# A change to a kernel

A Trainium2 kernel in Tile for eight cores. Each change is traced through the code before it is run; then its result is given, and at the end why.

## The inputs

From the reference program:

~~~python
D_MODEL = 1024
BATCH = 1
SEQ = 256
DEPTH = 2
D_MIX = D_MODEL
D_A = D_MIX // 4
H_A = 4
HD_A = D_A // H_A
CHUNK = 128
D_B = D_MIX // 2
H_B = 4
DH_B = D_B // (2 * H_B)
D_C = D_MIX // 4
G_C = 4
GD_C = D_C // G_C
POOL_WINDOWS = (2, 4, 8, 16)
D_IN = 2 * D_A + 3 * D_B + D_C
Q_BLOCK = 128
NUM_BUCKETS = 32
MAX_EXACT = NUM_BUCKETS // 2
MAX_DISTANCE = 128
D_FF = 2816
N_EXPERTS = 8
TOP_K = 2
D_FF_EXPERT = 3584
N_DENSE = (DEPTH + 1) // 2
N_MOE = DEPTH // 2
ALPHA = (2 * DEPTH) ** 0.25
BETA = (8 * DEPTH) ** -0.25
EPS = 1e-5
kernel_name = "hybrid_gmlp_diffattn_pool_moe_deepnorm"
F32 = jnp.float32
_drawn_inputs = setup_float32
def setup_float32(seed: int = 0) -> dict:
    key = jax.random.key(0)
    ks = jax.random.split(key, 24)
    nrm = lambda k, shape, sc: jax.random.normal(k, shape, F32) * sc
    return {
        "x": nrm(ks[0], (BATCH, SEQ, D_MODEL), 1.0),
        "w_in": nrm(ks[1], (DEPTH, D_MODEL, D_IN), D_MODEL ** -0.5),
        "w_out": nrm(ks[2], (DEPTH, D_MIX, D_MODEL), BETA * D_MIX ** -0.5),
        "gmlp_ws": nrm(ks[3], (DEPTH, H_A, CHUNK, CHUNK), CHUNK ** -0.5),
        "gmlp_bs": 1.0 + nrm(ks[4], (DEPTH, H_A, CHUNK), 0.02),
        "lam_q1": nrm(ks[5], (DEPTH, DH_B), 0.1),
        "lam_k1": nrm(ks[6], (DEPTH, DH_B), 0.1),
        "lam_q2": nrm(ks[7], (DEPTH, DH_B), 0.1),
        "lam_k2": nrm(ks[8], (DEPTH, DH_B), 0.1),
        "diff_subln_g": 1.0 + nrm(ks[9], (DEPTH, 2 * DH_B), 0.02),
        "rel_bias": nrm(ks[10], (NUM_BUCKETS, H_B), 0.5),
        "pool_w": nrm(ks[11], (DEPTH, G_C, GD_C, GD_C), GD_C ** -0.5),
        "pool_scale": 1.0 + nrm(ks[12], (DEPTH, D_C), 0.1),
        "ln1_g": 1.0 + nrm(ks[13], (DEPTH, D_MODEL), 0.02),
        "ln1_b": nrm(ks[14], (DEPTH, D_MODEL), 0.02),
        "ln2_g": 1.0 + nrm(ks[15], (DEPTH, D_MODEL), 0.02),
        "ln2_b": nrm(ks[16], (DEPTH, D_MODEL), 0.02),
        "ffn_w1": nrm(ks[17], (N_DENSE, D_MODEL, D_FF), D_MODEL ** -0.5),
        "ffn_w3": nrm(ks[18], (N_DENSE, D_MODEL, D_FF), D_MODEL ** -0.5),
        "ffn_w2": nrm(ks[19], (N_DENSE, D_FF, D_MODEL), BETA * D_FF ** -0.5),
        "router_w": nrm(ks[20], (N_MOE, D_MODEL, N_EXPERTS), D_MODEL ** -0.5),
        "moe_w1": nrm(ks[21], (N_MOE, N_EXPERTS, D_MODEL, D_FF_EXPERT), D_MODEL ** -0.5),
        "moe_w3": nrm(ks[22], (N_MOE, N_EXPERTS, D_MODEL, D_FF_EXPERT), D_MODEL ** -0.5),
        "moe_w2": nrm(ks[23], (N_MOE, N_EXPERTS, D_FF_EXPERT, D_MODEL), BETA * D_FF_EXPERT ** -0.5),
    }
def setup_float32(seed=0):
    import zlib
    import numpy as np
    out = dict(_drawn_inputs(seed))
    spreads = {}
    factors = {'gmlp_bs': 26.165, 'lam_q1': 2.706, 'diff_subln_g': 7.128, 'pool_scale': 3.912}
    for name, (base, spread) in spreads.items():
        noise = np.random.default_rng([zlib.crc32(name.encode()), seed]).standard_normal(out[name].shape)
        drawn = base * np.exp(spread * noise) if base else spread * noise
        out[name] = __import__('jax').numpy.asarray(drawn.astype(out[name].dtype))
    for name, factor in factors.items():
        out[name] = (out[name] * factor).astype(out[name].dtype)
    return out
def setup_inputs():
    return {k: jnp.asarray(v).astype(jnp.bfloat16) for k, v in setup_float32(0).items()}
~~~

## The kernel

This version passes the check below.

~~~python
import math
import numpy as np
import ml_dtypes
from concourse import mybir, bass
BF = mybir.dt.bfloat16
F32 = mybir.dt.float32
U32 = mybir.dt.uint32
I32 = mybir.dt.int32
ACT = mybir.ActivationFunctionType
ALU = mybir.AluOpType
AX = mybir.AxisListType
ALPHA = 4.0 ** 0.25
EPS = 1e-5
NEG = -1e30
ALL8 = ("core_a", "core_b", "hbm")
HEAD = ("core_a", "core_b")
GROUPS = [list(range(8))]
PUMP = (0, 4, 11, 4, 10, 4, 99)
def input_shard_spec():
    return {
        "gmlp_ws": (None, HEAD, None, None),
        "gmlp_bs": (None, HEAD, None),
        "rel_bias": (None, HEAD),
        "pool_w": (None, HEAD, None, None),
        "pool_scale": (None, HEAD),
        "ffn_w1": (None, None, ALL8),
        "ffn_w3": (None, None, ALL8),
        "ffn_w2": (None, ALL8, None),
        "moe_w1": (None, None, None, ALL8),
        "moe_w3": (None, None, None, ALL8),
        "moe_w2": (None, None, ALL8, None),
    }
def _bucket(d):
    if d < 16:
        return d
    v = 16 + int(math.log(np.float32(d) / 16) / math.log(128 / 16) * 16)
    return min(v, 31)
def _tables():
    cst = np.zeros((128, 7, 128), np.float32)
    cst[:, 0] = np.eye(128)
    cst[:, 1] = np.eye(128)[::-1]
    cst[:, 2] = 1.0 / 1024
    cst[:, 3] = 1.0 / 128
    cst[:, 4] = np.triu(np.ones((128, 128)), 1)
    cst[:, 5] = 1.0
    cst[:8, 6, 0:8] = np.triu(np.ones((8, 8)), 1)
    cst[:8, 6, 8:16] = np.eye(8)
    oh = np.zeros((2, 33, 2, 256), np.float32)
    for c in range(2):
        for j in range(256):
            d = 127 - j
            oh[c, _bucket(d) if d >= 0 else 32, 0, j] = 1
            d = 255 - j
            oh[c, _bucket(d) if c == 1 else 32, 1, j] = 1
    pm = np.zeros((8, 128, 2, 128), np.float32)
    for pid in range(8):
        h, c = divmod(pid, 2)
        w = (2, 4, 8, 16)[h]
        for t in range(128):
            tg = t + 128 * c
            cnt = min(tg + 1, w)
            for sg in range(tg - cnt + 1, tg + 1):
                if sg >= 128 * c:
                    pm[pid, sg - 128 * c, 0, t] += 1.0 / cnt
                else:
                    pm[pid, sg, 1, t] += 1.0 / cnt
            pm[pid, t, 0, t] -= 1.0
    b = ml_dtypes.bfloat16
    return cst.astype(b), oh.astype(b), pm.astype(b)
def kernel(tc, ins, outs):
    nc = tc.nc
    out = outs[0]
    V, S, T, G, Q = nc.vector, nc.scalar, nc.tensor, nc.gpsimd, nc.sync
    cst_np, oh_np, pm_np = _tables()
    cst_d = nc.inline_tensor(cst_np, "cst_tab")
    oh_d = nc.inline_tensor(oh_np, "oh_tab")
    pm_d = nc.inline_tensor(pm_np, "pm_tab")
    pid = nc.partition_id()
    hh = pid // 2
    cc_ = pid % 2
    from contextlib import ExitStack
    st = ExitStack()
    with st:
        wp = st.enter_context(tc.sbuf_pool(name="wp", bufs=1))
        sp = st.enter_context(tc.sbuf_pool(name="sp", bufs=1))
        EW = 7168 + 4096
        mega = wp.tile([128, 8, EW], BF, name="mega")
        def carve(e, lo, n, pat, **kw):
            return mega[:, e, lo:lo + n].rearrange(pat, **kw)
        early = [0]
        def E(shape, dt=BF):
            n = int(np.prod(shape[1:])) * (2 if dt == F32 else 1)
            lo = early[0]
            early[0] = lo + (n + 15) // 16 * 16
            assert early[0] <= EW
            a = mega[0:shape[0], 7, lo:lo + n]
            if dt == F32:
                a = a.bitcast(F32)
            names = "bcdefg"[:len(shape) - 1]
            return a.rearrange(f"p ({' '.join(names)}) -> p {' '.join(names)}", **dict(zip(names, shape[1:]))) if len(shape) > 2 else a
        wi = [carve(5, 0, 4608, "p (k n) -> p k n", k=8), carve(6, 3072, 4608, "p (k n) -> p k n", k=8)]
        f1 = carve(5, 4608, 2816, "p (k n) -> p k n", k=8)
        f3 = carve(5, 7424, 2816, "p (k n) -> p k n", k=8)
        f2 = carve(6, 0, 3072, "p (k n) -> p k n", k=3)
        wo1 = wp.tile([128, 2, 1024], BF, name="wo1")
        wo = [carve(6, 7680, 2048, "p (k n) -> p k n", k=2), wo1[:]]
        cst = wp.tile([128, 7, 128], BF, name="cst")
        S.dma_start(out=cst[:], in_=cst_d[:, :, :])
        ident, anti, o1024, o128, tri, ones, tri8 = (cst[:, i, :] for i in range(7))
        rel = wp.tile([33, 1], BF, name="rel")
        V.memset(rel[32:33, :], NEG)
        S.dma_start(out=rel[0:32, :], in_=ins["rel_bias"][:, :])
        oh = E([33, 512], BF)
        S.dma_start(out=oh[:], in_=oh_d[bass.ds(cc_, 1), :, :, :].rearrange("o p a b -> (o p) (a b)"))
        x_own = E([128, 1024], BF)
        Q.dma_start(out=x_own[:], in_=ins["x"][0, bass.ds(cc_ * 128, 128), :])
        x_oth = E([128, 1024], BF)
        Q.dma_start(out=x_oth[:], in_=ins["x"][0, bass.ds(128 - cc_ * 128, 128), :])
        GRP = ((0, 128, 512), (128, 128, 1024), (512, 64, 256), (448, 64, 0), (256, 128, 1536), (384, 64, 2048))
        def load_wi(l, lo, hi):
            src = ins["w_in"][l, :, :].rearrange("(k p) n -> p k n", p=128)
            return [Q.dma_start(out=wi[l][:, :, off:off + n], in_=src[:, :, bass.ds(hh * n + base, n)]) for off, n, base in GRP[lo:hi]]
        load_wi(0, 0, 4)
        held = load_wi(0, 4, 6)
        lnrow = E([66, 128], BF)
        for i, n in enumerate(("ln1_g", "ln1_b", "ln2_g", "ln2_b")):
            S.dma_start(out=lnrow[16 * i:16 * i + 16, :], in_=ins[n][:, :].rearrange("l (k p) -> (l k) p", p=128))
        S.dma_start(out=lnrow[64:66, :], in_=ins["diff_subln_g"][:, :])
        lamt = E([1, 4, 128], BF)
        for i, n in enumerate(("lam_q1", "lam_k1", "lam_q2", "lam_k2")):
            G.dma_start(out=lamt[:, i, :], in_=ins[n][:, :].rearrange("l d -> (l d)").rearrange("(o n) -> o n", o=1))
        wsn = E([128, 2, 128], BF)
        S.dma_start(out=wsn[:], in_=ins["gmlp_ws"][:, 0, :, :].rearrange("l t s -> t l s"))
        bsr = E([1, 2, 128], BF)
        G.dma_start(out=bsr[:], in_=ins["gmlp_bs"][:, :, :].rearrange("l o t -> o l t"))
        pm = E([128, 2, 128], BF)
        G.dma_start(out=pm[:], in_=pm_d[bass.ds(pid, 1), :, :, :].rearrange("o p a b -> (o p) a b"))
        pw = E([64, 2, 64], BF)
        G.dma_start(out=pw[:], in_=ins["pool_w"][:, 0, :, :].rearrange("l c d -> c l d"))
        psr = wp.tile([128, 2], BF, name="psr")
        G.dma_start(out=psr[64:128, :], in_=ins["pool_scale"][:, :].rearrange("l d -> d l"))
        def load_wo(l):
            w = ins["w_out"][l, :, :]
            held.append(Q.dma_start(out=wo[l][0:64, 0, :], in_=w[bass.ds(hh * 64, 64), :]))
            held.append(Q.dma_start(out=wo[l][64:128, 0, :], in_=w[bass.ds(hh * 64 + 768, 64), :]))
            held.append(Q.dma_start(out=wo[l][:, 1, :], in_=w[bass.ds(hh * 128 + 256, 128), :]))
        x_tok = E([32, 1024], BF)
        for c in range(2):
            held.append(Q.dma_start(out=x_tok[16 * c:16 * c + 16, :], in_=ins["x"][0, bass.ds(pid * 16 + 128 * c, 16), :]))
        load_wo(0)
        held.append(Q.dma_start(out=f1, in_=ins["ffn_w1"][0, :, :].rearrange("(k p) n -> p k n", p=128)))
        held.append(Q.dma_start(out=f3, in_=ins["ffn_w3"][0, :, :].rearrange("(k p) n -> p k n", p=128)))
        held.append(Q.dma_start(out=f2[:, 0:2, :], in_=ins["ffn_w2"][0, 0:256, :].rearrange("(k p) n -> p k n", p=128)))
        held.append(Q.dma_start(out=f2[0:96, 2, :], in_=ins["ffn_w2"][0, 256:352, :]))
        rw = wp.tile([128, 8, 8], BF, name="rw")
        held.append(Q.dma_start(out=rw[:], in_=ins["router_w"][0, :, :].rearrange("(k p) n -> p k n", p=128)))
        dinfo = mybir.DependencyInfo(mybir.DependencyClass.Sync, mybir.DependencyReason.DATA)
        pending = []
        issued = []
        def pump(n, after=None):
            for i in range(min(n, len(pending))):
                d = pending.pop(0)()
                if after is not None and i < 4:
                    tc.add_manual_dep(d.ins, after.ins.name, dinfo, reason="pace")
                if len(issued) >= 4:
                    tc.add_manual_dep(d.ins, issued[-4].ins.name, dinfo, reason="pace")
                issued.append(d)
        def later(out, in_):
            pending.append(lambda: Q.dma_start(out=out, in_=in_))
        def load_moe(e):
            w13 = carve(e, 0, 7168, "p (k j n) -> p k j n", k=8, j=2)
            for j, n in enumerate(("moe_w1", "moe_w3")):
                src = ins[n][0, e, :, :].rearrange("(k p) n -> p k n", p=128)
                for k in range(0, 8, 4):
                    later(w13[:, k:k + 4, j, :], src[:, k:k + 4, :])
            w2 = mega[:, e, 7168:EW].rearrange("p (k n) -> p k n", k=4)
            later(w2[64:128, 0, :], ins["moe_w2"][0, e, 0:64, :])
            src = ins["moe_w2"][0, e, 64:448, :].rearrange("(k p) n -> p k n", p=128)
            later(w2[:, 3, :], src[:, 2, :])
            later(w2[:, 1:3, :], src[:, 0:2, :])
        src = ins["w_in"][1, :, :].rearrange("(k p) n -> p k n", p=128)
        for off, n, base in (GRP[0], GRP[2], GRP[1], GRP[3]) + GRP[4:]:
            later(wi[1][:, :, off:off + n], src[:, :, bass.ds(hh * n + base, n)])
        src = ins["w_out"][1, :, :]
        later(wo[1][0:64, 0, :], src[bass.ds(hh * 64, 64), :])
        later(wo[1][64:128, 0, :], src[bass.ds(hh * 64 + 768, 64), :])
        later(wo[1][:, 1, :], src[bass.ds(hh * 128 + 256, 128), :])
        for e in range(8):
            load_moe(e)
        burst = iter(PUMP)
        pump(next(burst))
        held += issued
        ps1 = ExitStack()
        pp = ps1.enter_context(tc.psum_pool(name="pp", bufs=2))
        def P(shape, dt=F32, tag="a"):
            return pp.tile(shape, dt, name=f"ps_{tag}", tag=tag)
        onesr = E([1, 128], BF)
        V.memset(onesr[:], 1.0)
        onesf = E([1, 128], F32)
        V.memset(onesf[:], 1.0)
        epst = wp.tile([128, 1], F32, name="epst")
        V.memset(epst[:], EPS)
        junk = wp.tile([1, 8], F32, name="junk")
        nosync = mybir.DependencyInfo(mybir.DependencyClass.NoSync, mybir.DependencyReason.DATA)
        ORDER = {mybir.EngineType.PE, mybir.EngineType.Activation, mybir.EngineType.DVE}
        LI = [0.8 - 0.6 * math.exp(-0.3 * l) for l in range(2)]
        def rsqrt(o, i, bias=None, scale=1.0):
            S.activation(o, i, ACT.Ln, bias=epst[0:o.shape[0]] if bias is None else bias, scale=scale)
            S.activation(o, o, ACT.Exp, scale=-0.5)
        def warm(f, x):
            if f == ACT.Ln:
                S.preload_act_table_set("natural_log_exp_and_others")
                return
            S.activation(junk[0:1, 0:1], x, f, bias=epst[0:1], scale=0.0)
        def silu(t, a):
            S.activation(t, a, ACT.Silu)
        lexp = wp.tile([1, 4], F32, name="lexp")
        nlam = wp.tile([128, 2], F32, name="nlam")
        prm = wp.tile([128, 66], F32, name="prm")
        gq = wp.tile([128, 2], F32, name="gq")
        prm4 = prm[:, 0:64].rearrange("p (n l k) -> p n l k", n=4, l=2)
        psc = wp.tile([128, 2], F32, name="psc")
        wsT = E([128, 2, 128], BF)
        resid = sp.tile([128, 8, 2, 16], F32, name="resid0", tag="xf")
        lneg = wp.tile([1, 2], F32, name="lneg")
        bt = E([128, 2, 128])
        bvec = E([1, 512], BF)
        xT = sp.tile([128, 8, 256], BF, name="xT", tag="xT")
        def turn_x(b, xt):
            for half in range(2):
                pt = P([128, 4, 128], BF, "t")
                for k in range(4):
                    T.transpose(pt[:, k, :], xt[:, (half * 4 + k) * 128:(half * 4 + k + 1) * 128], ident)
                (S.copy if b and half else V.tensor_copy)(out=xT[:, half * 4:half * 4 + 4, b * 128:b * 128 + 128], in_=pt[:])
        def bias_table():
            pb = P([1, 512], F32, "a")
            T.matmul(pb[:], lhsT=rel[:], rhs=oh[:], start=True, stop=True)
            V.tensor_copy(out=bvec[:], in_=pb[:])
            for i in range(2):
                row = bvec[0:1, i * 256:i * 256 + 128]
                d = Q.dma_start(out=bt[:, i, :], in_=bass.AP(row.tensor, row.offset, [list(row.ap[0]), [1, 128], [1, 128]]))
            for h in held:
                tc.add_manual_dep(h.ins, d.ins.name, nosync, reason="bias first")
        lsum = wp.tile([1, 4], F32, name="lsum")
        def lam_sums():
            lprod = E([1, 2, 128], F32)
            V.tensor_tensor(lprod[:], lamt[:, 0::2, :], lamt[:, 1::2, :], ALU.mult)
            V.tensor_reduce(out=lsum[:], in_=lprod[:].rearrange("o a (l d) -> o (a l) d", l=2), axis=AX.X, op=ALU.add)
        def lam_final():
            V.tensor_tensor(lneg[:], lexp[:, 2:4], lexp[:, 0:2], ALU.subtract)
            for l in range(2):
                V.tensor_scalar(lneg[:, l:l + 1], lneg[:, l:l + 1], -LI[l], None, ALU.add)
            plam = P([128, 2], F32, "b")
            T.matmul(plam[:], lhsT=onesf[:], rhs=lneg[:], start=True, stop=True)
            V.tensor_copy(out=nlam[:], in_=plam[:])
        def params():
            pln = P([128, 66], BF, "b")
            T.transpose(pln[:], lnrow[:], ident[0:66, 0:66])
            pws = P([128, 2, 128], BF, "b")
            for l in range(2):
                T.transpose(pws[:, l, :], wsn[:, l, :], ident)
            V.tensor_copy(out=wsT[:], in_=pws[:])
            for l in range(2):
                G.affine_select(out=wsT[:, l, :], in_=wsT[:, l, :], pattern=[[1, 128]], compare_op=ALU.is_ge, fill=0.0, base=0, channel_multiplier=-1)
            V.tensor_copy(out=prm[:], in_=pln[:])
            for l in range(2):
                V.tensor_scalar(gq[:, l:l + 1], prm[:, 64 + l:65 + l], 1.0 - LI[l], None, ALU.mult)
            V.tensor_copy(out=psc[64:128, :], in_=psr[64:128, :])
        zero = carve(5, 10240, 512, "p (o n) -> p (o n)", o=1)
        V.memset(zero, 0.0)
        def busy(n, x=None):
            pj = P([128, 512], F32, "p")
            for _ in range(n):
                if x is None:
                    T.matmul(pj[:], lhsT=ident, rhs=cst[:, 0:4, :].rearrange("p a b -> p (a b)"), start=True, stop=True)
                else:
                    T.matmul(pj[:], lhsT=x[:, 0:128], rhs=x, start=True, stop=True)
        def turn_tok():
            ptc = P([128, 8, 2, 16], BF, "t")
            for k in range(8):
                T.transpose(ptc[:, k, :, :].rearrange("p c t -> p (c t)"), x_tok[:, k * 128:k * 128 + 128], ident[0:32, 0:32])
            S.copy(out=resid[:], in_=ptc[:])
        def allgather(src, dst, pat):
            n = src.shape[-1] // 2
            with tc.collective(replica_groups=GROUPS, shared_outs=[dst], sems=1) as cc:
                inc = 0
                for i in range(2):
                    inc += cc.remote_dma_broadcast_einops(dst[:, :, i * n:i * n + n], src[:, i * n:i * n + n], remote_sem=cc.sems[0], repeat=pat)
                cc.wait_inc(cc.sems[0], inc, acquire=[dst])
        def alltoall(src, dst, pat, parts=1):
            n = src.shape[-1] // parts
            with tc.collective(replica_groups=GROUPS, shared_outs=[dst], sems=1) as cc:
                inc = 0
                for i in range(parts):
                    inc += cc.remote_dma_broadcast_einops(dst[:, :, i * n:i * n + n], src[:, :, i * n:i * n + n], remote_sem=cc.sems[0], rearrange=pat)
                cc.wait_inc(cc.sems[0], inc, acquire=[dst])
        qz = []
        for l in range(2):
            z = E([128, 2, 128])
            G.memset(z[:], 0.0)
            qz.append(z)
        early[0] += 512
        mark = early[0]
        def mix(l, xT):
            w = wi[l]
            def projT(off, n, ntok, tag):
                p = P([n, ntok], F32, tag)
                for k in range(8):
                    T.matmul(p[:], lhsT=w[:, k, off:off + n], rhs=xT[:, k, 0:ntok], start=(k == 0), stop=(k == 7))
                return p
            qT = qz[l]
            kT = E([128, 256], BF)
            uT = E([64, 128], F32)
            va = E([128, 64], F32)
            if l == 0:
                warm(ACT.Gelu, epst[0:1])
                busy(5, zero)
                turn_x(0, x_own)
                bias_table()
                busy(2, zero)
            pq = projT(0, 128, 128, "a")
            V.tensor_scalar(qT[0:64, 0, :], pq[0:64, :], 0.125, None, ALU.mult)
            S.activation(qT[64:128, 1, :], pq[64:128, :], ACT.Copy, scale=0.125)
            if l == 0:
                turn_x(1, x_oth)
            def keys():
                pk = projT(128, 128, 256, "a")
                V.tensor_copy(out=kT[:], in_=pk[:])
            if l == 0:
                lam_sums()
                keys()
            pva = P([128, 64], F32, "b")
            for k in range(8):
                T.matmul(pva[:], lhsT=xT[:, k, 0:128], rhs=w[:, k, 512:576], start=(k == 0), stop=(k == 7))
            S.activation(va[:], pva[:], ACT.Gelu)
            pu = projT(448, 64, 128, "b")
            S.activation(uT[:], pu[:], ACT.Gelu)
            warm(ACT.Ln, uT[0:1, 0:1])
            pl = [P([128, 256], F32, "ap"[m]) for m in range(2)]
            bts = bt[:].rearrange("p a b -> p (a b)")
            for m in (1, 0):
                T.matmul(pl[m][:], lhsT=anti, rhs=bts, start=True, stop=False)
            if l:
                keys()
            for m in (1, 0):
                T.matmul(pl[m][:], lhsT=qT[:, m, :], rhs=kT[:], start=False, stop=True)
            mx = [E([128, 1], F32) for m in range(2)]
            pe = [E([128, 256], BF) for m in range(2)]
            sm = [E([128, 1], F32) for m in range(2)]
            bst = E([128, 6], F32)
            mv = E([128, 2], F32)
            if l == 0:
                S.activation(lexp[:], lsum[:], ACT.Exp)
            for m in (1, 0):
                V.tensor_reduce(out=mx[m][:], in_=pl[m][:], axis=AX.X, op=ALU.max, negate=True)
                S.activation(pe[m][:], pl[m][:], ACT.Exp, bias=mx[m][:], accum_out=sm[m][:])
            if l == 0:
                lam_final()
            V.bn_stats(bst[:], va[:])
            V.bn_aggr(mv[:], bst[:])
            rc = [E([128, 1], F32) for m in range(4)]
            V.reciprocal(rc[0][:], sm[1][:])
            vv = E([128, 2, 192], BF)
            pv = [P([128, 192], F32, "p") for b in range(2)]
            for b in range(2):
                for k in range(8):
                    T.matmul(pv[b][:], lhsT=xT[:, k, b * 128:b * 128 + 128], rhs=w[:, k, 256:448], start=(k == 0), stop=(k == 7))
                S.copy(out=vv[:, b, :], in_=pv[b][:])
            V.scalar_tensor_tensor(rc[1][:], sm[0][:], nlam[:, l:l + 1], rc[0][:], ALU.mult, ALU.mult)
            at = E([128, 256], BF)
            V.scalar_tensor_tensor(at[:], pe[1][:], rc[1][:], pe[0][:], ALU.mult, ALU.add)
            V.scalar_tensor_tensor(rc[2][:], sm[0][:], EPS, sm[0][:], ALU.mult, ALU.mult)
            pat_ = P([128, 2, 128], BF, "t")
            for b in range(2):
                T.transpose(pat_[:, b, :], at[:, b * 128:b * 128 + 128], ident)
            aT = E([128, 2, 128], BF)
            V.tensor_copy(out=aT[:], in_=pat_[:])
            if l == 0:
                params()
            rsqrt(mv[:, 1:2], mv[:, 1:2])
            po = P([128, 128], F32, "a")
            for b in range(2):
                T.matmul(po[:], lhsT=aT[:, b, :], rhs=vv[:, b, 0:128], start=(b == 0), stop=(b == 1))
            pc = P([64, 128], F32, "b")
            for b in range(2):
                T.matmul(pc[:], lhsT=vv[:, b, 128:192], rhs=pm[:, b, :], start=(b == 0), stop=(b == 1))
            yT = [E([128, 128], BF) for i in range(2)]
            sq = E([128, 128], BF)
            S.activation(sq[:], po[:], ACT.Square, accum_out=rc[3][:])
            rsqrt(rc[3][:], rc[3][:], rc[2][:], 1.0 / 128)
            vn = E([128, 64], BF)
            V.tensor_scalar(vn[:], va[:], mv[:, 0:1], mv[:, 1:2], ALU.subtract, ALU.mult)
            yc = E([64, 128], BF)
            V.tensor_copy(out=yc[:], in_=pc[:])
            psg = P([64, 128], F32, "p")
            T.matmul(psg[:], lhsT=onesr[:, 0:64], rhs=bsr[:, l, :], start=True, stop=False)
            T.matmul(psg[:], lhsT=vn[:], rhs=wsT[:, l, :], start=False, stop=True)
            pc2 = P([128, 128], F32, "b")
            T.matmul(pc2[64:128, :], lhsT=pw[:, l, :], rhs=yc[:], start=True, stop=True)
            S.activation(yT[0][64:128, :], pc2[64:128, :], ACT.Copy, scale=psc[64:128, l:l + 1])
            V.tensor_tensor(yT[0][0:64, :], uT[:], psg[:], ALU.mult)
            on = E([128, 128], BF)
            V.tensor_scalar(on[:], po[:], rc[3][:], None, ALU.mult)
            pon = P([128, 128], BF, "t")
            T.transpose(pon[:], on[:], ident)
            V.tensor_scalar(yT[1][:], pon[:], gq[:, l:l + 1], None, ALU.mult)
            if l == 0:
                turn_tok()
            fo = sp.tile([128, 8, 8, 16], BF, name=f"fm{l}", tag="fo")
            ph = [P([128, 4, 8, 16], F32, "ab"[half]) for half in range(2)]
            for i in range(2):
                for half in range(2):
                    for kk in range(4):
                        k = half * 4 + kk
                        T.matmul(ph[half][:, kk, :, :].rearrange("p s t -> p (s t)"), lhsT=wo[l][:, i, k * 128:k * 128 + 128], rhs=yT[i][:], start=(i == 0 and kk == 0), stop=(i == 1), skip_group_check=True)
                    if i:
                        last = (S.copy if half else V.tensor_copy)(out=fo[:, :, half * 4:half * 4 + 4, :], in_=ph[half][:].rearrange("p k s t -> p s k t"))
            busy(5)
            pump(next(burst), last)
            return fo
        def mixer(l, xT, res):
            early[0] = mark
            with tc.manual_schedule(engines=ORDER):
                fo = mix(l, xT)
            rc = sp.tile([128, 8, 8, 16], BF, name=f"rm{l}", tag="rc")
            alltoall(fo[:].rearrange("p s k t -> p s (k t)"), rc[:].rearrange("p r k t -> p r (k t)"), "R p S t -> S p R t")
            pr = P([128, 2, 8, 16], F32, "b")
            for h in range(4):
                T.matmul(pr[:].rearrange("p c k t -> p (c k t)"), lhsT=ident, rhs=rc[:, 2 * h:2 * h + 2, :, :].rearrange("p c k t -> p (c k t)"), start=(h == 0), stop=(h == 3))
            return lnorm(pr[:].rearrange("p c k t -> p k c t"), res, 0, l)
        def lnorm(h, res, which, l):
            with tc.manual_schedule(engines=ORDER):
                return lnorm_(h, res, which, l)
        def lnorm_(h, res, which, l):
            early[0] = mark
            r = E([128, 8, 2, 16], F32)
            for c in range(2):
                V.scalar_tensor_tensor(r[:, :, c, :], res[:, :, c, :], ALPHA, h[:, :, c, :], ALU.mult, ALU.add)
            r3 = r[:].rearrange("p k c t -> p k (c t)")
            rb = E([128, 8, 32])
            S.copy(out=rb[:], in_=r3)
            sq = E([128, 8, 32])
            V.tensor_tensor(sq[:], r3, r3, ALU.mult)
            pst = [P([128, 32], F32, "ab"[j]) for j in range(2)]
            for p, x in zip(pst, (rb, sq)):
                for k in range(8):
                    T.matmul(p[:], lhsT=o1024, rhs=x[:, k, :], start=(k == 0), stop=(k == 7))
            if (which, l) != (2, 1):
                busy(20 if l == 0 else 17)
            m2 = sp.tile([128, 32], F32, name="m2", tag="m2")
            rstd = sp.tile([128, 32], F32, name="rstd", tag="rstd")
            mean = sp.tile([128, 32], F32, name="mean", tag="mean")
            V.tensor_copy(out=mean[:], in_=pst[0][:])
            V.scalar_tensor_tensor(m2[:], pst[0][:], -1.0, mean[:], ALU.mult, ALU.mult)
            V.tensor_tensor(rstd[:], pst[1][:], m2[:], ALU.add)
            V.tensor_scalar(rstd[:], rstd[:], 0.0, None, ALU.max)
            rsqrt(rstd[:], rstd[:])
            if (which, l) != (2, 1):
                warm({(0, 0): ACT.Silu, (2, 0): ACT.Gelu, (0, 1): ACT.Ln}[which, l], rstd[0:1, 0:1])
            t = E([128, 8, 32], F32)
            g = prm4[:, which, l, :].rearrange("p (k o) -> p k o", o=1).to_broadcast([128, 8, 32])
            b = prm4[:, which + 1, l, :].rearrange("p (k o) -> p k o", o=1).to_broadcast([128, 8, 32])
            V.tensor_tensor(t[:], r3, mean[:].rearrange("p (o n) -> p o n", o=1).to_broadcast([128, 8, 32]), ALU.subtract)
            V.tensor_tensor(t[:], t[:], g, ALU.mult)
            for i in (0, 4):
                V.tensor_tensor(t[:, i:i + 4, :], t[:, i:i + 4, :], rstd[:].rearrange("p (o n) -> p o n", o=1).to_broadcast([128, 4, 32]), ALU.mult)
            xn = sp.tile([128, 8, 32], BF, name="xn", tag="xn")
            for i in (0, 4):
                last = V.tensor_tensor(xn[:, i:i + 4, :], t[:, i:i + 4, :], b[:, i:i + 4, :], ALU.add)
            xf = sp.tile([128, 8, 2, 16], F32, name="xf", tag="xf")
            G.tensor_tensor(xf[:].rearrange("p k c t -> p k (c t)"), t[:], b, ALU.add)
            if (which, l) != (2, 1):
                pump(next(burst), last)
            return xn, xf
        def gather(xn, n):
            xA = sp.tile([128, 8, 8, 32], BF, name="xA" + n, tag="xA")
            allgather(xn[:].rearrange("p k t -> p (k t)"), xA[:].rearrange("p r k t -> p r (k t)"), "R p f -> S p R f")
            return xA
        def reduce_partials(fo):
            rc = sp.tile([128, 8, 256], BF, name="fr", tag="rc")
            alltoall(fo[:].rearrange("p s k t -> p s (k t)"), rc[:], "R p S t -> S p R t", 2)
            pr = P([128, 8, 2, 16], F32, "a")
            for k in range(8):
                T.matmul(pr[:].rearrange("p k c t -> p (k c t)"), lhsT=ident, rhs=rc[:, k, :], start=(k == 0), stop=(k == 7))
            return pr
        xn, res = mixer(0, xT, resid)
        x1 = gather(xn, "a")
        hT = sp.tile([128, 3, 256], BF, name="hT", tag="hT")
        with tc.manual_schedule(engines=ORDER):
            for f in range(3):
                n = 128 if f < 2 else 96
                pab = P([128, 2, 256], F32, "a")
                for j, w in enumerate((f1, f3)):
                    for k in range(8):
                        T.matmul(pab[0:n, j, :], lhsT=w[:, k, f * 128:f * 128 + n], rhs=x1[:, :, k, :], start=(k == 0), stop=(k == 7))
                th = sp.tile([128, 256], F32, name="th", tag="th")
                silu(th[0:n], pab[0:n, 0, :])
                V.tensor_tensor(hT[0:n, f, :], th[0:n], pab[0:n, 1, :], ALU.mult)
            warm(ACT.Ln, th[0:1, 0:1])
            fo = sp.tile([128, 8, 8, 32], BF, name="fo", tag="fo")
            pf = [P([128, 2, 8, 32], F32, "bp"[j2 // 2]) for j2 in range(4)]
            for fs in ((0, 1), (2,)):
                for j2 in range(4):
                    for jj in range(2):
                        j = j2 * 2 + jj
                        for f in fs:
                            n = 128 if f < 2 else 96
                            T.matmul(pf[j2][:, jj, :, :].rearrange("p s t -> p (s t)"), lhsT=f2[0:n, f, j * 128:j * 128 + 128], rhs=hT[0:n, f, :], start=(f == jj == 0), stop=(f == 2 and jj == 1), skip_group_check=True)
                    if 2 in fs:
                        last = (V.tensor_copy if j2 % 2 else S.copy)(out=fo[:, :, j2 * 2:j2 * 2 + 2, :], in_=pf[j2][:].rearrange("p k s t -> p s k t"))
        busy(6, hT[:, 0:2, :].rearrange("p f n -> p (f n)"))
        pump(next(burst), last)
        pr = reduce_partials(fo)
        xn, res = lnorm(pr[:], res, 2, 0)
        x2 = gather(xn, "b")
        xT1 = sp.tile([128, 8, 256], BF, name="xT1", tag="xT")
        x25 = x2[:].rearrange("p r k (c t) -> p k r c t", c=2)
        V.tensor_copy(out=xT1[:, :, 0:128].rearrange("p k (r t) -> p k r t", r=8), in_=x25[:, :, :, bass.ds(cc_, 1), :].rearrange("p k r o t -> p k r (o t)"))
        S.copy(out=xT1[:, :, 128:256].rearrange("p k (r t) -> p k r t", r=8), in_=x25[:, :, :, bass.ds(1 - cc_, 1), :].rearrange("p k r o t -> p k r (o t)"))
        xn, res = mixer(1, xT1, res)
        xg = gather(xn, "c")
        for e in range(8):
            G.memset(mega[0:64, e, 7168:8192], 0.0)
        x3t = sp.tile([128, 8, 256], BF, name="x3", tag="xT")
        def x3(k, b):
            return x3t[:, k, b * 128:b * 128 + 128]
        io256 = wp.tile([128, 256], BF, name="io256")
        G.iota(io256[:], pattern=[[1, 256]], base=0, channel_multiplier=0, allow_small_or_imprecise_dtypes=True)
        i8 = io256[:, 0:8].rearrange("p (o n) -> p o n", o=1).to_broadcast([128, 2, 8])
        def oh_of(e):
            if e > 3:
                oh = mega[:, 1, 3072 + 512 * e:3584 + 512 * e].rearrange("p (b s) -> p b s", b=2)
            else:
                oh = sp.tile([128, 2, 256], BF, name="ohe", tag="ohe", bufs=2)
            for b in range(2):
                (G if e > 1 else V).tensor_scalar(oh[:, b, :], io256[:], pos[:, b, e:e + 1], None, ALU.is_equal)
            return oh
        with tc.manual_schedule(engines=ORDER):
            for b in range(2):
                for copy, lo, hi in ((V.tensor_copy, 0, 4), (S.copy, 4, 6), (G.tensor_copy, 6, 8)):
                    copy(out=x3t[:, lo:hi, b * 128:b * 128 + 128].rearrange("p k (r t) -> p k r t", r=4), in_=xg[:, 4 * b:4 * b + 4, lo:hi, :].rearrange("p r k t -> p k r t"))
            plg = [P([128, 8], F32, "ab"[b]) for b in range(2)]
            xn3 = sp.tile([128, 2, 8, 128], BF, name="xn3", tag="rc")
            m8 = sp.tile([128, 2, 8], F32, name="m8")
            ix = sp.tile([128, 2, 8], U32, name="ix")
            def turns(b):
                for half in range(2):
                    pt = P([128, 4, 128], BF, "tp"[half])
                    for k in range(4):
                        T.transpose(pt[:, k, :], x3(half * 4 + k, b), ident)
                    S.copy(out=xn3[:, b, half * 4:half * 4 + 4, :], in_=pt[:])
            for b in range(2):
                for k in range(8):
                    T.matmul(plg[b][:], lhsT=x3(k, b), rhs=rw[:, k, :], start=(k == 0), stop=(k == 7))
                V.max(m8[:, b, :], plg[b][:])
                V.max_index(ix[:, b, :], m8[:, b, :], plg[b][:])
                if b == 0:
                    turns(0)
            turns(1)
            busy(1)
            ixf = sp.tile([128, 2, 2], F32, name="ixf")
            V.tensor_copy(out=ixf[:], in_=ix[:, :, 0:2])
            e12 = sp.tile([128, 2, 2, 8], F32, name="e12")
            for j in range(2):
                V.tensor_tensor(e12[:, j, :, :], i8, ixf[:, :, j:j + 1].to_broadcast([128, 2, 8]), ALU.is_equal)
            sel = sp.tile([128, 2, 8], BF, name="sel")
            V.tensor_tensor(sel[:], e12[:, 0, :, :], e12[:, 1, :, :], ALU.add)
            dd = sp.tile([128, 2, 1], F32, name="dd")
            pct = P([8, 1], F32, "b")
            for b in range(2):
                T.matmul(pct[:], lhsT=sel[:, b, :], rhs=ones[:, 0:1], start=(b == 0), stop=(b == 1))
            ppos = P([128, 2, 8], F32, "a")
            T.matmul(ppos[:, 0, :], lhsT=tri, rhs=sel[:, 0, :], start=True, stop=True)
            T.matmul(ppos[:, 1, :], lhsT=ones, rhs=sel[:, 0, :], start=True, stop=False)
            T.matmul(ppos[:, 1, :], lhsT=tri, rhs=sel[:, 1, :], start=False, stop=True)
            pos = sp.tile([128, 2, 8], F32, name="pos")
            V.tensor_scalar(pos[:], sel[:], -1000.0, 1000.0, ALU.mult, ALU.add)
            V.tensor_tensor(dd[:], m8[:, :, 1:2], m8[:, :, 0:1], ALU.subtract)
            ctr = sp.tile([8, 128], BF, name="ctr")
            V.tensor_copy(out=ctr[:], in_=pct[:].to_broadcast([8, 128]))
            pO = P([128, 16], F32, "b")
            T.matmul(pO[:], lhsT=ctr[:], rhs=tri8[0:8, 0:16], start=True, stop=True)
            V.tensor_tensor(pos[:], pos[:], ppos[:], ALU.add)
            ebi = sp.tile([1, 16], I32, name="ebi")
            V.tensor_scalar(ebi[:, 8:16], pO[0:1, 8:16], 1.0, None, ALU.max)
            V.tensor_copy(out=ebi[:, 0:8], in_=pO[0:1, 0:8])
            off = sp.tile([128, 8], F32, name="off")
            V.tensor_copy(out=off[:], in_=pO[:, 0:8])
            oh = oh_of(0)
            S.activation(dd[:], dd[:], ACT.Exp)
            warm(ACT.Silu, dd[0:1, 0:1, 0])
            gg = sp.tile([128, 2, 2], F32, name="gg")
            G.tensor_scalar(gg[:, :, 0:1], dd[:], 1.0, None, ALU.add)
            V.reciprocal(gg[:, :, 0:1], gg[:, :, 0:1])
            G.tensor_tensor(gg[:, :, 1:2], dd[:], gg[:, :, 0:1], ALU.mult)
            val = sp.tile([128, 2, 8], F32, name="val")
            G.tensor_tensor(val[:], pos[:], off[:].rearrange("p (o n) -> p o n", o=1).to_broadcast([128, 2, 8]), ALU.add)
            idx = sp.tile([128, 2, 2], F32, name="idx")
            for j in range(2):
                G.tensor_tensor(e12[:, j, :, :], e12[:, j, :, :], val[:], ALU.mult)
        V.tensor_reduce(out=idx[:], in_=e12[:], axis=AX.X, op=ALU.add)
        idq = sp.tile([128, 4, 4], F32, name="idq")
        for q in range(4):
            G.tensor_scalar(idq[:, q, :], idx[:].rearrange("p j b -> p (j b)"), -128.0 * q, None, ALU.add)
        ps1.close()
        yT = mega[:, 0, 0:6144].rearrange("p (d s) -> p d s", d=8)
        ohg = mega[:, 0, 6144:7168].rearrange("p (b s) -> p b s", b=2)
        o2 = mega[:, 0, 7168:8192].rearrange("p (b s) -> p b s", b=2)
        gtb = mega[:, 1, 0:1024].rearrange("p (q t) -> p q t", q=4)
        yN = mega[:, 1, 1024:5120].rearrange("p (i n) -> p i n", i=4)
        t3 = wo1[:, 0, :].rearrange("p (f n) -> p f n", f=4)
        xgb = [sp.tile([128, 8, 256], BF, name=f"xg{i}", tag=t) for i, t in enumerate(("xT", "xA"))]
        hb = sp.tile([128, 2, 4, 256], BF, name="hb", tag="fo")
        G.memset(hb[0:64, :, 0, :], 0.0)
        th = sp.tile([128, 4, 256], BF, name="th2", tag="hT")
        G.memset(th[:], 0.0)
        with tc.psum_pool(name="pb", bufs=1) as pbp:
            B = [pbp.tile([128, 2, 256], F32, name=f"bank{i}") for i in range(8)]
            def half_t(i):
                return B[i][:].rearrange("p a b -> p (a b)").bitcast(BF).rearrange("p (d n) -> p d n", d=8)
            def fetch(e, oh):
                xg = xgb[e % 2]
                for q in range(4):
                    pt = B[3 + q % 2]
                    for kk in range(2):
                        for b in range(2):
                            T.matmul(pt[:, kk, :].shape_from_register(sPE[e]), lhsT=xn3[:, b, 2 * q + kk, :], rhs=oh[:, b, :].shape_from_register(sPE[e]), start=(b == 0), stop=(b == 1))
                    if q % 2:
                        S.activation(xg[:, 2 * q:2 * q + 2, :].shape_from_register(sA[e][0]), pt[:].shape_from_register(sA[e][0]), ACT.Copy)
                    else:
                        V.tensor_copy(out=xg[:, 2 * q:2 * q + 2, :].shape_from_register(sV[e][0]), in_=pt[:].shape_from_register(sV[e][0]))
                    yield
            nu = [0]
            def up(e):
                x = xgb[e % 2]
                for g in range(4):
                    pa = B[nu[0] % 3]
                    nu[0] += 1
                    cs = (2 * g, 2 * g + 1)[:2 if g < 3 else 1]
                    for c in cs:
                        for k in range(8):
                            lo = k * 896 + c * 128
                            T.matmul(pa[:, c % 2, :].shape_from_register(sPE[e]), lhsT=mega[:, e, lo:lo + 128], rhs=x[:, k, :].shape_from_register(sPE[e]), start=(k == 0), stop=(k == 7))
                    for c in cs:
                        for half in range(2 if c < 3 else (1 if c == 3 else 0)):
                            S.activation(th[64 - 64 * half:128 - 64 * half, c + half, :].shape_from_register(sA[e][1]), pa[64 * half:64 * half + 64, c % 2, :].shape_from_register(sA[e][1]), ACT.Silu)
                        lo = 64 if c == 3 else 0
                        if c >= 3:
                            S.activation(t3[lo:128, c - 3, :].shape_from_register(sA[e][1]), pa[lo:128, c % 2, :].shape_from_register(sA[e][1]), ACT.Copy)
                            V.tensor_tensor(hb[lo:128, e % 2, c - 3, :], th[lo:128, c - 3, :], t3[lo:128, c - 3, :], ALU.mult)
                    yield
            def down(e):
                for q in range(4):
                    py = B[5 + q % 2]
                    for i in range(2):
                        for f in range(4):
                            lo = 7168 + f * 1024 + (2 * q + i) * 128
                            T.matmul(py[:, i, :].shape_from_register(sPE[e]), lhsT=mega[:, e, lo:lo + 128], rhs=hb[:, e % 2, f, :].shape_from_register(sPE[e]), start=(f == 0), stop=(f == 3))
                    (S.copy if q % 2 else V.tensor_copy)(out=yT[:, 2 * q:2 * q + 2, bass.ds(ofs[e], 256)], in_=py[:])
                    yield
            acc = [B[i] for i in (3, 4, 0, 2)]
            def turn(q, banks):
                y = yN[:, q, :]
                for h, bank in enumerate(banks):
                    pt = half_t(bank)
                    for d in range(4):
                        T.transpose(pt[:, d, :], yT[:, 4 * h + d, q * 128:q * 128 + 128], ident)
                    (V.tensor_copy if h else S.copy)(out=y[:, 512 * h:512 * h + 512], in_=pt[:, 0:4, :].rearrange("p d n -> p (d n)"))
            def combine(qs):
                for i in range(4):
                    for q in qs:
                        for j in (2 * i, 2 * i + 1):
                            T.matmul(acc[i][:, j % 2, :], lhsT=yN[:, q, j * 128:j * 128 + 128], rhs=gtb[:, q, :], start=(q == 0 and j % 2 == 0), stop=(q == 3 and j % 2 == 1), skip_group_check=True)
            with tc.manual_schedule(engines=ORDER | {mybir.EngineType.Pool}):
                for b in B[5:8]:
                    T.matmul(b[:].rearrange("p a b -> p (a b)"), lhsT=ident, rhs=xn3[:, 0, 0:4, :].rearrange("p k n -> p (k n)"), start=True, stop=True)
                PEe, ACe, DVe = mybir.EngineType.PE, mybir.EngineType.Activation, mybir.EngineType.DVE
                why = "counts of 256 tokens and their exclusive sums"
                _, cnt = nc.values_load_multi_w_load_instructions(ebi[:, 8:16], engines=[PEe, ACe, DVe], min_val=1, max_val=256, skip_runtime_bounds_check_because=why)
                _, ofs = nc.values_load_multi_w_load_instructions(ebi[:, 0:8], engines=[ACe, DVe], min_val=0, max_val=512, skip_runtime_bounds_check_because=why)
                def shapes(eng, lists):
                    regs = [eng.shape_register(i) for i in range(len(lists))]
                    for i in range(0, len(lists), 4):
                        eng.move_shape(regs[i:i + 4], lists[i:i + 4])
                    return regs
                sPE = shapes(T, [[(1, cnt[e])] for e in range(8)])
                KIND = ([(1, None), (256, 2)], [(1, None)])
                sV_, sA_ = (shapes(eng, [[(a, cnt[e] if b is None else b) for a, b in kind] for kind in KIND for e in range(8)]) for eng in (V, S))
                sV, sA = ([[r[8 * i + e] for i in range(2)] for e in range(8)] for r in (sV_, sA_))
                ohs = [oh, oh_of(1)]
                for _ in fetch(0, oh):
                    pass
                gates = []
                for e in range(8):
                    part = {"U": up(e)}
                    if e < 7:
                        part["F"] = fetch(e + 1, ohs[e + 1])
                    if e < 6:
                        ohs.append(oh_of(e + 2))
                    if e > 0:
                        part["D"] = down(e - 1)
                    for i, p in enumerate("UFFUFUFU" if e == 0 else "UFFUFDUFDUDD" if e < 7 else "UDDUDDU"):
                        next(part[p])
                    for _ in range(2):
                        if gates:
                            gates.pop(0)()
                    if e == 1:
                        def gate(eng, b, q):
                            eng.tensor_scalar(ohg[:, b, q * 128:q * 128 + 128], io256[:, 0:128], idq[:, q, b:b + 1], gg[:, b, 0:1], ALU.is_equal, ALU.mult)
                            eng.tensor_scalar(o2[:, b, q * 128:q * 128 + 128], io256[:, 0:128], idq[:, q, 2 + b:3 + b], gg[:, b, 1:2], ALU.is_equal, ALU.mult)
                        def gate_sum(eng, b):
                            eng.tensor_tensor(ohg[:, b, :], ohg[:, b, :], o2[:, b, :], ALU.add)
                        gates += [lambda b=b, q=q: gate(G, b, q) for b in range(2) for q in range(4)] + [lambda b=b: gate_sum(G, b) for b in range(2)]
                pt = half_t(7)
                for q in range(4):
                    for b in range(2):
                        T.transpose(pt[:, 2 * q + b, :], ohg[:, b, q * 128:q * 128 + 128], ident)
                V.tensor_copy(out=gtb.rearrange("p q t -> p (q t)"), in_=pt[:].rearrange("p d n -> p (d n)"))
                turn(0, (5, 6))
                next(part["U"])
                turn(1, (7, 2))
                combine((0,))
                for _ in down(7):
                    pass
                combine((1,))
                turn(2, (7, 1))
                turn(3, (5, 6))
                combine((2, 3))
                fo = sp.tile([128, 8, 8, 32], BF, name="fo2", tag="fo")
                for j in range(4):
                    (V.tensor_copy if j % 2 else S.copy)(out=fo[:, :, j * 2:j * 2 + 2, :], in_=acc[j][:].rearrange("p k (s t) -> p s k t", s=8))
                warm(ACT.Ln, None)
        ps2 = ExitStack()
        pp = ps2.enter_context(tc.psum_pool(name="pp2", bufs=2))
        busy(6)
        pr = reduce_partials(fo)
        xn, _ = lnorm(pr[:], res, 2, 1)
        xo = sp.tile([32, 1024], BF, name="xo", tag="rc")
        for half in range(2):
            pt = P([32, 4, 128], BF, "t")
            for k in range(4):
                T.transpose(pt[:, k, :], xn[:, half * 4 + k, :], ident)
            (V.tensor_copy if half else S.copy)(out=xo[:, 512 * half:512 * half + 512], in_=pt[:].rearrange("p k n -> p (k n)"))
        oA = mega[0:32, 0, 0:8192].rearrange("p (r n) -> p r n", r=8)
        allgather(xo[:], oA, "R p f -> S p R f")
        for c in range(2):
            Q.dma_start(out=out[0, c * 128:c * 128 + 128, :].rearrange("(r t) n -> t r n", r=8), in_=oA[16 * c:16 * c + 16, :, :])
        ps2.close()
~~~

## The check

Each version is built for the chip and then run in the instruction-level simulator with its race detector on. The run must end, and the outputs must be finite and agree with the reference within bounds. A version can fail by a data race, a semaphore race, a deadlock, NaN or inf, wrong values, a read of memory that it has not written, or a refusal by the build. The simulator fills memory that was never written with NaN and refuses most reads of bytes that still belong to an earlier tile. Tile gives a tile its slot at its first write; tiles of one tag take their slots in the order in which the code first writes them, while other ready work may be reordered; a deadlock over slots is found when the kernel is built.

## Change 1, to the kernel above

~~~diff
--- before.py
+++ after.py
@@ -677,7 +677,6 @@
                 PEe, ACe, DVe = mybir.EngineType.PE, mybir.EngineType.Activation, mybir.EngineType.DVE
                 why = "counts of 256 tokens and their exclusive sums"
                 _, cnt = nc.values_load_multi_w_load_instructions(ebi[:, 8:16], engines=[PEe, ACe, DVe], min_val=1, max_val=256, skip_runtime_bounds_check_because=why)
-                _, ofs = nc.values_load_multi_w_load_instructions(ebi[:, 0:8], engines=[ACe, DVe], min_val=0, max_val=512, skip_runtime_bounds_check_because=why)
                 def shapes(eng, lists):
                     regs = [eng.shape_register(i) for i in range(len(lists))]
                     for i in range(0, len(lists), 4):
@@ -685,11 +684,15 @@
                     return regs
                 sPE = shapes(T, [[(1, cnt[e])] for e in range(8)])
                 KIND = ([(1, None), (256, 2)], [(1, None)])
-                sV_, sA_ = (shapes(eng, [[(a, cnt[e] if b is None else b) for a, b in kind] for kind in KIND for e in range(8)]) for eng in (V, S))
-                sV, sA = ([[r[8 * i + e] for i in range(2)] for e in range(8)] for r in (sV_, sA_))
-                ohs = [oh, oh_of(1)]
+                def walks(eng, i, es):
+                    return shapes(eng, [[(a, cnt[e] if b is None else b) for a, b in KIND[i]] for e in es])
+                sV = [[r] for r in walks(V, 0, range(4))]
+                sA = [list(r) for r in zip(walks(S, 0, range(8)), walks(S, 1, range(8)))]
                 for _ in fetch(0, oh):
                     pass
+                ohs = [oh, oh_of(1)]
+                sV += [[r] for r in walks(V, 0, range(4, 8))]
+                _, ofs = nc.values_load_multi_w_load_instructions(ebi[:, 0:8], engines=[ACe, DVe], min_val=0, max_val=512, skip_runtime_bounds_check_because=why)
                 gates = []
                 for e in range(8):
                     part = {"U": up(e)}
~~~

### Trace

1. The hunks in order.
 - The `ofs` load from `ebi[:, 0:8]` on ACT and DVE moves from before the shape setup to after `fetch(0, oh)`.
 - `sV_, sA_` (16 shape registers on each of V and S) become `walks`. `sV` gets 4 registers from KIND[0] for experts 0..3, then 4 more for 4..7 after the fetch. `sA` gets 8 of KIND[0] and 8 of KIND[1] before the fetch.
 - `ohs = [oh, oh_of(1)]` moves after `fetch(0, oh)`. It touches tag `ohe` (bufs=2), `io256`, `pos` and the V queue.

2. Shape register numbers. `shapes` writes `regs = [eng.shape_register(i) for i in range(len(lists))]`, so numbering restarts at 0 on every call. Before the change there was one call per engine: T with 8 lists, V with 16, S with 16, so indices 0..7 and 0..15 were distinct. After it, V is called with 4 lists twice, and S with 8 lists twice. Do the calls share registers?
 - S: `walks(S, 0, range(8))` takes indices 0..7 and moves `[(1, cnt[e]), (256, 2)]` into them. `zip` evaluates its arguments before iterating, so `walks(S, 1, range(8))` then takes 0..7 again and moves `[(1, cnt[e])]` into them.
 - V: the first call puts experts 0..3 in 0..3; the second, after fetch 0, puts experts 4..7 in 0..3.
 If `shape_register(i)` names physical register i, which its integer argument indicates, both engines overwrite live shapes. Whether it could instead allocate afresh is not printed; but the old code's index `i` over the whole list reads as a register number.

3. Effect on S. The fetch on ACT uses `xg[:, 2 * q:2 * q + 2, :].shape_from_register(sA[e][0])` for q = 1 and 3. Register e now holds the one-dimension walk `(1, cnt[e])`, not `(1, cnt[e]), (256, 2)`. For expert 0, q=1, the copy covers `xg[:, 2, 0:cnt]` and leaves `xg[:, 3, 0:cnt]` unwritten. The same holds for q=3: plane 7 is unwritten. The reader is `rhs=x[:, k, :].shape_from_register(sPE[e])` for k=0..7, which reads planes 3 and 7 over cnt columns.

4. What those planes hold. `xgb` tiles are new tiles `xg0`, `xg1` on tags `xT` and `xA`; no memset precedes them (of the tiles made beside them here, only `hb` and `th` get `G.memset`). So plane 3 of `xg0` either was never written under that tile or still belongs to `x3`, the previous `xT` tile. The simulator refuses most reads of bytes of an earlier tile. That meets `up(0)`, g=0, k=3, the first PE pass.

5. Could the builder react earlier to the mismatch? `shape_from_register` is given a register handle; a builder that keeps the dims with the handle might compare `xg[:, 2:4, :]` (two free dims) with a one-dim shape. The operand `out` is 3-D, yet hb-style uses on PE already apply a one-dim shape to 2-D operands. No printed line shows such a test of the current contents, so refusal at build is possible but unsupported.

6. Effect on V. `fetch(0)` runs with register 0 = cnt[0], correct. After `sV += ...`, registers 0..3 hold cnt[4..7]. `fetch(1)` uses `sV[1][0]`, register 1, now cnt[5]. If cnt[5] < cnt[1], columns cnt[5]..cnt[1] of planes 0, 1, 4, 5 of `xg1` go unwritten and PE reads them; if larger, extra columns of the PSUM bank are read beyond what PE wrote in this fetch. This is a second, later fault of the same kind.

7. The moved `ofs`. Its users are `bass.ds(ofs[e], 256)` in `down`, first reached at e=1. The load now stands before that loop, on ACT and DVE, the two engines of the copies in `down`. `ebi[:, 0:8]` is written by `V.tensor_copy(out=ebi[:, 0:8], ...)` earlier and not overwritten. This closes.

8. The moved `oh_of(1)`. `ohs[1]` is first read by `fetch(1, ohs[1])` in loop trip e=0, after the list is built. `oh_of(0)` and `oh_of(1)` take the two `ohe` slots; `oh_of(2)` is written in trip 0 and waits for `fetch(0)`'s matmuls, issued already. V's `pos` inputs remain. Sound.

9. Weighing. The moves of `ofs` and `oh_of` are in order. The restart of register numbering in `shapes` is the fault, and on S it is certain on any counts: half of each ACT gather is not written. `up(0)` reads plane 3 of `xg0`, which no instruction wrote under that tile and whose bytes were `x3`'s. A refused read comes before any value could be compared. The forecast is a read of unwritten or foreign data; wrong values would be next, if the old bytes were let through, with a build refusal a lesser possibility.

Verdict before the run: it reads memory that it has not written, or goes out of bounds (chance of passing: 5 in 100).

### Result

The version read memory that it had not written, or went out of bounds.

~~~text
concourse.bass_interp.WorkerFailure: Worker process crashed during simulation: 1 (exit code 1), 2 (exit code 1), 3 (exit code 1), 4 (exit code 1), 5 (exit code 1), 6 (exit code 1), 7 (exit code 1), 8 (exit code 1)
Worker 1 raised RuntimeError: Attempt to read data for sbuf tensor xg0_1050 (id: 70) accessed memory that's potentially conflicting with
- x3_938 (line 524, id: 52)
(The other workers' errors are in this exception's `raised`, and on stderr.)
~~~

## Trying a fix

Steps 2 to 4 found this fault: worker 1's refused read of `xg0_1050` (id 70) meets bytes of `x3_938` (id 52, line 524). Each walk needs its own register number across calls; a base in `shapes` supplies it and also mends step 6's slip on V.

~~~diff
--- before.py
+++ after.py
@@ -678,6 +678,6 @@
                 why = "counts of 256 tokens and their exclusive sums"
                 _, cnt = nc.values_load_multi_w_load_instructions(ebi[:, 8:16], engines=[PEe, ACe, DVe], min_val=1, max_val=256, skip_runtime_bounds_check_because=why)
-                def shapes(eng, lists):
-                    regs = [eng.shape_register(i) for i in range(len(lists))]
+                def shapes(eng, lists, base=0):
+                    regs = [eng.shape_register(base + i) for i in range(len(lists))]
                     for i in range(0, len(lists), 4):
                         eng.move_shape(regs[i:i + 4], lists[i:i + 4])
@@ -686,5 +686,5 @@
                 KIND = ([(1, None), (256, 2)], [(1, None)])
                 def walks(eng, i, es):
-                    return shapes(eng, [[(a, cnt[e] if b is None else b) for a, b in KIND[i]] for e in es])
+                    return shapes(eng, [[(a, cnt[e] if b is None else b) for a, b in KIND[i]] for e in es], 8 * i + es[0])
                 sV = [[r] for r in walks(V, 0, range(4))]
                 sA = [list(r) for r in zip(walks(S, 0, range(8)), walks(S, 1, range(8)))]
~~~

ACT now holds KIND[0] in 0..7 and KIND[1] in 8..15, and V holds experts 0..3 in 0..3 and 4..7 in 4..7. These are the passing version's numbers, so no count grows and no live walk is overwritten. The groups of four keep their boundaries. What remains is a second fault in the split moves or the later `ofs` load, hidden until now; both stand before their first uses, so the risk is small. Chance of passing: 93 in 100.

The patched version passed the check.

The run confirms that distinct register numbers per engine end the refused read; the patched version was not run on a chip. The patch cures the fault and gives up nothing of the change: the split walks, the later `ofs` load and the later `oh_of(1)` all stay. The base for S and the base for V were tested only together, so neither is proven alone. No other printed place needs mending.

## Why change 1 failed

The rule, from the code and borne out by the repair: a shape register serves its latest `move_shape`, so two walks that are both still to be used on one engine need different numbers. Before the change, one call of `shapes` per engine counted through the whole list, which kept the numbers apart.

By the code a chip would be harmed too, since the even-numbered experts, which gather into `xg0`, would multiply leftover `x3` values (not run).

The trace in hindsight. Steps 2, 3 and 4 decided it and hold. Step 2 took `i` to be a physical register number, a guess about an unprinted method; the result and the repair bear it out. Step 5's doubt is settled: the build accepted the one-dimension walk. Step 4 left open unwritten or foreign bytes; they were `x3`'s. The second fault, step 6's V registers 0..3 reloaded for experts 4..7, is absent from the patched version, where `es[0]` is 4; no run shown separates its effect.

To carry over. When one call that loads shape registers is split into several, list the register indices each call takes per engine, and check that no later call reloads an index whose earlier shape is still used.
